# Hybrid transformer block with differential attention, retention, cross-attention and gated feed-forward

A Trainium2 kernel in Tile, and a series of changes to it. Each change is traced through the code, then its result is given.

The kernel streams the weights, except the last 512 rows of `w_down`, through `plan`, a list of chunks of 128 x 1024 values: SyncE loads a chunk into `raw`, ScalarE and VectorE split it into `hi` and `lo`, and TensorE multiplies it with three matmuls per product in `mm3`. For each chunk `run_plan` runs its `early` calls, loads and splits ahead, runs its `before` calls, then `c["use"]`, then `c["evac"]`, and then, where `c["side"]` is set, `step_side()`, which advances each generator in `side` by one `yield`. Those generators carry the work between the big products: memory statistics, input transposes, attention heads, norms and the residual transpose. The phases are memory, mixing, cross-attention and feed-forward; each opens its own SBUF pool, while accumulators use two PSUM pools, `ps_acc` and `ps_aux`, of four banks each. The framework derives the semaphores from the order in which the code emits reads and writes of each tile.

## The inputs

The reference program's inputs, by name, type and shape:

~~~text
x: float32 [1, 512, 2048]
mem: float32 [1, 256, 2048]
norm_mix_g: float32 [1, 2048]
w_in: float32 [1, 2048, 6144]
lambda_q1: float32 [1, 128]
lambda_k1: float32 [1, 128]
lambda_q2: float32 [1, 128]
lambda_k2: float32 [1, 128]
da_subln_g: float32 [1, 256]
w_o: float32 [1, 2048, 2048]
norm_x_g: float32 [1, 2048]
norm_mem_g: float32 [1, 2048]
w_xq: float32 [1, 2048, 2048]
w_xk: float32 [1, 2048, 2048]
w_xv: float32 [1, 2048, 2048]
w_xo: float32 [1, 2048, 2048]
norm_ffn_g: float32 [1, 2048]
w_gate: float32 [1, 2048, 5632]
w_up: float32 [1, 2048, 5632]
w_down: float32 [1, 5632, 2048]
norm_f_g: float32 [2048]
~~~

## The kernel

This version passes the check below.

~~~python
import math
from contextlib import ExitStack
import numpy as np
import concourse.bass as bass
import concourse.tile as tile
from concourse import mybir
from concourse.masks import make_identity
from concourse._compat import with_exitstack
F32 = mybir.dt.float32
F32R = mybir.dt.float32r
I32 = mybir.dt.int32
AF = mybir.ActivationFunctionType
ALU = mybir.AluOpType
AX = mybir.AxisListType
PSUM = bass.MemoryType.PSUM
DRAM = bass.MemoryType.DRAM
P = 128
D = 2048
KT = D // P
T = 512
NT = T // P
MEM = 256
MT = MEM // P
HEADS = 4
DFF = 5632
NB = DFF // 512
EPS = 1e-6
LAM_INIT = 0.8 - 0.6 * math.exp(-0.3 * 0)
C_DQ, C_DK, C_DV, C_RQ, C_RK, C_RV, C_RG = 0, 1024, 2048, 3072, 3584, 4096, 5120
SM = 128 ** -0.5
SX = 512 ** -0.5
LOADS_AHEAD = 6
SPLITS_AHEAD = 3
G_MIX, G_X, G_FFN, G_SUB, G_LAM = 0, 16, 32, 48, 50
NG = 54
def alibi_table():
    slopes = (2.0 ** (-8.0 * np.arange(1, HEADS + 1) / HEADS)).astype(np.float32)
    q = np.arange(P)[:, None]
    u = np.arange(T)[None, :]
    dist = q + (T - P) - u
    out = np.where(dist[None] >= 0, -slopes[:, None, None].astype(np.float64) * dist[None], -1e30)
    return (out / SM).astype(np.float32)
def decay_table():
    lg = np.log(1.0 - 2.0 ** (-5.0 - np.arange(HEADS))).astype(np.float32).astype(np.float64)
    j = np.arange(P)[:, None]
    t = np.arange(-P, T)[None, :]
    e = t - j
    out = np.where(e[None] >= 0, np.exp(lg[:, None, None] * np.maximum(e, 0)[None]), 0.0)
    return (out * SM).astype(np.float32)
@with_exitstack
def hybrid_block_kernel(ctx, tc, x, mem, norm_mix_g, w_in, lq1, lk1, lq2, lk2, subln_g, w_o, norm_x_g,
                        norm_mem_g, w_xq, w_xk, w_xv, w_xo, norm_ffn_g, w_gate, w_up, w_down, norm_f_g,
                        alibi, decay, out):
    nc = tc.nc
    x, mem, w_in, w_o = x[0], mem[0], w_in[0], w_o[0]
    w_xq, w_xk, w_xv, w_xo = w_xq[0], w_xk[0], w_xv[0], w_xo[0]
    w_gate, w_up, w_down, out = w_gate[0], w_up[0], w_down[0], out[0]
    ctx.enter_context(tc.manual_schedule())
    const = ctx.enter_context(tc.tile_pool(name="const", bufs=1))
    res = ctx.enter_context(tc.tile_pool(name="res", bufs=1))
    wp = ctx.enter_context(tc.tile_pool(name="wp", bufs=1))
    dram = ctx.enter_context(tc.tile_pool(name="dram", bufs=1, space=DRAM))
    ps_acc = ctx.enter_context(tc.tile_pool(name="ps_acc", bufs=4, space=PSUM))
    ps_aux = ctx.enter_context(tc.tile_pool(name="ps_aux", bufs=4, space=PSUM))
    def acc(name="acc"):
        return ps_acc.tile([P, 512], F32, tag="acc", name=name)
    def aux(name="aux"):
        return ps_aux.tile([P, 512], F32, tag="aux", name=name)
    phase = ExitStack()
    mp = phase.enter_context(tc.tile_pool(name="mp", bufs=1))
    ident = const.tile([P, P], F32, name="ident")
    make_identity(nc, ident)
    ones = const.tile([P, P], F32, name="ones")
    nc.vector.memset(ones, 1.0)
    gmrow = mp.tile([KT, P], F32, name="gmrow")
    nc.scalar.dma_start(out=gmrow, in_=norm_mem_g[0].rearrange("(k p) -> k p", p=P))
    grow = mp.tile([NG, P], F32, name="grow")
    for at, g in ((G_MIX, norm_mix_g), (G_X, norm_x_g), (G_FFN, norm_ffn_g)):
        nc.gpsimd.dma_start(out=grow[at:at + KT, :], in_=g[0].rearrange("(k p) -> k p", p=P))
    nc.gpsimd.dma_start(out=grow[G_SUB:G_SUB + 2, :], in_=subln_g[0].rearrange("(k p) -> k p", p=P))
    for n, v in enumerate((lq1, lk1, lq2, lk2)):
        nc.gpsimd.dma_start(out=grow[G_LAM + n:G_LAM + n + 1, :], in_=v)
    gm_ps = aux("gm_ps")
    nc.tensor.transpose(gm_ps[:, :KT], gmrow, ident[:KT, :KT])
    gm = const.tile([P, KT], F32, name="gm")
    nc.vector.tensor_copy(gm, gm_ps[:, :KT])
    gc = const.tile([P, NG], F32, name="gc")
    lam2 = const.tile([P, 2], F32, name="lam2")
    elam = const.tile([P, 2], F32, name="elam")
    lam = const.tile([P, 1], F32, name="lam")
    gsub = const.tile([P, 2], F32, name="gsub")
    def gains():
        g_ps = aux("g_ps")
        nc.tensor.transpose(g_ps[:, :NG], grow, ident[:NG, :NG])
        nc.vector.tensor_copy(gc, g_ps[:, :NG])
        for n in range(2):
            a = G_LAM + 2 * n
            nc.vector.tensor_tensor(out=lam2[:, n:n + 1], in0=gc[:, a:a + 1], in1=gc[:, a + 1:a + 2], op=ALU.mult)
        nc.vector.tensor_scalar(out=gsub, in0=gc[:, G_SUB:G_SUB + 2], scalar1=float(1.0 - LAM_INIT), scalar2=None,
                                op0=ALU.mult)
        yield
        l_ps = aux("l_ps")
        nc.tensor.matmul(l_ps[:, :2], ones, lam2, start=True, stop=True)
        nc.scalar.activation(elam, l_ps[:, :2], AF.Exp)
        nc.vector.scalar_tensor_tensor(out=lam, in0=elam[:, 0:1], scalar=float(LAM_INIT), in1=elam[:, 1:2],
                                       op0=ALU.add, op1=ALU.subtract)
    def tmp():
        return wp.tile([P, T], F32, tag="tmp", name="tmp", bufs=2)
    def split(hi, lo, src, scale=None):
        if scale is None:
            nc.scalar.copy(hi, src)
            nc.vector.tensor_tensor(out=lo, in0=src, in1=hi.bitcast(F32), op=ALU.subtract)
        else:
            nc.scalar.activation(hi, src, AF.Copy, scale=scale)
            nc.vector.scalar_tensor_tensor(out=lo, in0=src, scalar=scale, in1=hi.bitcast(F32),
                                           op0=ALU.mult, op1=ALU.subtract)
    def mm3(out_ap, lhs, rhs, first, last):
        (lh, ll), (rh, rl) = lhs, rhs
        nc.tensor.matmul(out_ap, lh, rh, start=first, stop=False)
        nc.tensor.matmul(out_ap, lh, rl, start=False, stop=False)
        nc.tensor.matmul(out_ap, ll, rh, start=False, stop=last)
    def rsqrt(dst, ss, n, pool):
        w = dst.shape[-1]
        v = pool.tile([P, w], F32, tag="rs_v", name="rs_v")
        nh = pool.tile([P, w], F32, tag="rs_h", name="rs_h")
        y = pool.tile([P, w], I32, tag="rs_y", name="rs_y")
        t = pool.tile([P, w], F32, tag="rs_t", name="rs_t")
        nc.vector.tensor_scalar(out=v, in0=ss, scalar1=1.0 / n, scalar2=EPS, op0=ALU.mult, op1=ALU.add)
        nc.vector.tensor_scalar(out=y, in0=v.bitcast(I32), scalar1=-0.5, scalar2=1597463007.0,
                                op0=ALU.mult, op1=ALU.add)
        nc.vector.tensor_scalar(out=nh, in0=v, scalar1=-0.5, scalar2=None, op0=ALU.mult)
        yf = y.bitcast(F32)
        for it in range(3):
            nc.vector.tensor_tensor(out=t, in0=yf, in1=yf, op=ALU.mult)
            nc.vector.tensor_tensor(out=t, in0=t, in1=nh, op=ALU.mult)
            nc.vector.scalar_tensor_tensor(out=dst if it == 2 else yf, in0=t, scalar=1.5, in1=yf,
                                           op0=ALU.add, op1=ALU.mult)
    def across(dst, cols):
        n = cols.shape[-1]
        dg = tmp()
        for t in range(n):
            nc.vector.tensor_scalar(out=dg[:, t * P:(t + 1) * P], in0=ident, scalar1=cols[:, t:t + 1], scalar2=None,
                                    op0=ALU.mult)
        yield
        b_ps = aux("b_ps")
        for t in range(n):
            nc.tensor.matmul(b_ps[:, t * P:(t + 1) * P], ones, dg[:, t * P:(t + 1) * P], start=True, stop=True)
        yield
        nc.vector.tensor_copy(dst, b_ps[:, :n * P])
    def token_sums(dst, sq):
        s_ps = aux("s_ps")
        n = dst.shape[-1]
        for t in range(n):
            nc.tensor.matmul(s_ps[:, t:t + 1], sq[:, t * P:(t + 1) * P], ones[:, 0:1], start=True, stop=True)
        nc.vector.tensor_copy(dst, s_ps[:, :n])
    plan = []
    raws, halves, side = {}, {}, []
    count = {"load": 0, "split": 0, "acc": 0}
    def load(i):
        raw = wp.tile([P, 1024], F32, tag="raw", name="raw", bufs=4)
        raws[i] = raw
        for view, src in plan[i]["src"](raw):
            nc.sync.dma_start(out=view, in_=src)
    def halve(i):
        raw = raws.pop(i)
        hi = wp.tile([P, 1024], F32R, tag="hi", name="hi", bufs=3)
        lo = wp.tile([P, 1024], F32R, tag="lo", name="lo", bufs=3)
        split(hi, lo, raw)
        halves[i] = (hi, lo)
    def step_side():
        for g in list(side):
            if next(g, "end") == "end":
                side.remove(g)
    def drain():
        while side:
            step_side()
    def load_more(upto):
        while count["load"] < min(upto, len(plan)):
            load(count["load"])
            count["load"] += 1
    def split_more(upto):
        while count["split"] < min(upto, len(plan)):
            halve(count["split"])
            count["split"] += 1
    def run_plan():
        for i, c in enumerate(plan):
            for f in c["early"]:
                f()
            load_more(i + LOADS_AHEAD)
            split_more(i + SPLITS_AHEAD)
            for f in c["before"]:
                f()
            c["use"](*halves.pop(i))
            if c["evac"] is not None:
                c["evac"]()
            if c["side"]:
                step_side()
            if c["hook"] is not None:
                side.append(c["hook"]())
    def add(src, use, evac, hook):
        plan.append({"src": src, "use": use, "evac": evac, "hook": hook, "early": [], "before": [], "side": True})
    def cols_chunk(w, k0, nk, *pieces):
        width = sum(n for _, n in pieces)
        def srcs(raw):
            v = raw.rearrange("p (k n) -> p k n", k=nk)
            at = 0
            for c0, n in pieces:
                yield v[:, :, at:at + n], w[k0:k0 + nk * P, c0:c0 + n].rearrange("(k p) n -> p k n", p=P)
                at += n
        assert nk * width == 1024
        return srcs
    def order(nk, nbanks, last):
        return [(a, b) for a in range(nbanks if last else nk) for b in range(nk if last else nbanks)]
    def feature_major(w, pieces, nk_total, rhs_of, n_moving, finish, hook=None, row0=0, bank=acc):
        width = sum(n for _, n in pieces)
        nk = 1024 // width
        nout = width // P
        banks = {}
        for k0 in range(0, nk_total, nk):
            last = k0 + nk >= nk_total
            def use(hi, lo, k0=k0, last=last):
                rhs = [rhs_of(k0 + kk) for kk in range(nk)]
                for a, b in order(nk, nout, last):
                    kk, o = (b, a) if last else (a, b)
                    if k0 == 0 and kk == 0:
                        banks[o] = bank(name="fm")
                    c = kk * width + o * P
                    mm3(banks[o][:, :n_moving], (hi[:, c:c + P], lo[:, c:c + P]), rhs[kk],
                        k0 + kk == 0, k0 + kk == nk_total - 1)
            add(cols_chunk(w, row0 + k0 * P, nk, *pieces), use,
                (lambda: [finish(o, banks[o]) for o in range(nout)]) if last else None, hook if last else None)
    def token_major(w, pieces, nk_total, lhs_of, ntok, finish, hook=None, row0=0):
        width = sum(n for _, n in pieces)
        nk = 1024 // width
        banks = {}
        for k0 in range(0, nk_total, nk):
            last = k0 + nk >= nk_total
            def use(hi, lo, k0=k0, last=last):
                for a, b in order(nk, ntok, last):
                    kk, t = (b, a) if last else (a, b)
                    if k0 == 0 and kk == 0:
                        banks[t] = acc(name="tm")
                    c = kk * width
                    mm3(banks[t][:, :width], lhs_of(k0 + kk, t), (hi[:, c:c + width], lo[:, c:c + width]),
                        k0 + kk == 0, k0 + kk == nk_total - 1)
            add(cols_chunk(w, row0 + k0 * P, nk, *pieces), use,
                (lambda: [finish(t, banks[t]) for t in range(ntok)]) if last else None, hook if last else None)
    xT = [res.tile([P, T], F32, name=f"xT{k}") for k in range(KT)]
    ah = [res.tile([P, T], F32R, name=f"ah{k}") for k in range(KT)]
    al = [res.tile([P, T], F32R, name=f"al{k}") for k in range(KT)]
    ssq = const.tile([P, T], F32, name="ssq")
    rx = const.tile([P, NT], F32, name="rx")
    xk_d = dram.tile([HEADS * P, 4 * MEM], F32, name="xk_d")
    h_d = dram.tile([HEADS * MEM, D], F32, name="h_d")
    def act_rhs(k):
        return ah[k], al[k]
    def act_lhs(k, t):
        return ah[k][:, t * P:(t + 1) * P], al[k][:, t * P:(t + 1) * P]
    mh = [mp.tile([P, MEM], F32R, name=f"mh{k}") for k in range(KT)]
    ml = [mp.tile([P, MEM], F32R, name=f"ml{k}") for k in range(KT)]
    ss_m = mp.tile([P, MT, 4], F32, name="ss_m")
    rm = mp.tile([P, MT], F32, name="rm")
    rm_bc = mp.tile([P, MEM], F32, name="rm_bc")
    def load_mem(g):
        for t in range(MT):
            nc.sync.dma_start(out=xT[MT * g + t], in_=mem[t * P:(t + 1) * P, g * 512:(g + 1) * 512])
    def turn_mem(k0):
        m_ps = aux("m_ps")
        for k2 in range(2):
            for t in range(MT):
                c = (k0 + k2) % 4 * P
                nc.tensor.transpose(m_ps[:, (k2 * MT + t) * P:(k2 * MT + t + 1) * P],
                                    xT[MT * (k0 // 4) + t][:, c:c + P], ident)
        for k2 in range(2):
            k = k0 + k2
            split(mh[k], ml[k], m_ps[:, k2 * MEM:(k2 + 1) * MEM], gm[:, k:k + 1])
    def start():
        load_mem(0)
        load_more(2)
        load_mem(1)
        load_more(4)
        load_mem(2)
        load_mem(3)
        turn_mem(0)
        split_more(1)
    def mem_stats():
        for g in range(4):
            for t in range(MT):
                junk = tmp()
                nc.scalar.activation(junk, xT[MT * g + t], AF.Square, accum_out=ss_m[:, t, g:g + 1])
            yield
        sm2 = mp.tile([P, MT], F32, name="sm2")
        nc.vector.tensor_reduce(out=sm2, in_=ss_m, op=ALU.add, axis=AX.X)
        rsqrt(rm, sm2, D, mp)
        yield
        yield from across(rm_bc, rm)
        yield
    def mem_rhs(k):
        return mh[k], ml[k]
    xv = {}
    def plan_memory(h):
        def fin_v(o, ps):
            if o == 0:
                xv[h] = (mp.tile([P, 4, MEM], F32R, tag="xvh", name="xvh", bufs=1),
                         mp.tile([P, 4, MEM], F32R, tag="xvl", name="xvl", bufs=1))
            split(xv[h][0][:, o, :], xv[h][1][:, o, :], ps[:, :MEM])
        def fin_k(o, ps):
            kst = mp.tile([P, MEM], F32, tag="kst", name="kst", bufs=4)
            nc.vector.tensor_tensor(out=kst, in0=ps[:, :MEM], in1=rm_bc, op=ALU.mult)
            nc.sync.dma_start(out=xk_d[h * P:(h + 1) * P, o * MEM:(o + 1) * MEM], in_=kst)
        feature_major(w_xv, [(h * 512, 512)], KT, mem_rhs, MEM, fin_v)
        feature_major(w_xk, [(h * 512, 512)], KT, mem_rhs, MEM, fin_k)
        for c0 in range(0, D, 512):
            def fin_h(t, ps, c0=c0):
                hst = mp.tile([P, 512], F32, tag="hst", name="hst", bufs=3)
                nc.scalar.activation(hst, ps, AF.Copy, scale=rm[:, t:t + 1])
                r0 = h * MEM + t * P
                nc.scalar.dma_start(out=h_d[r0:r0 + P, c0:c0 + 512], in_=hst)
            def lhs(k, t):
                return xv[h][0][:, k, t * P:(t + 1) * P], xv[h][1][:, k, t * P:(t + 1) * P]
            token_major(w_xo, [(c0, 512)], 4, lhs, MT, fin_h, row0=h * 512)
    ss_x = mp.tile([P, NT, 8], F32, name="ss_x")
    def prepare_x():
        yield from mem_stats()
        yield from gains()
        stages = {}
        def fetch(g):
            stages[g] = mp.tile([P, NT, 256], F32, tag="stage", name="x_st", bufs=2)
            nc.sync.dma_start(out=stages[g], in_=x[:, g * 256:(g + 1) * 256].rearrange("(t p) c -> p t c", p=P))
        fetch(0)
        yield
        yield
        for g in range(8):
            st = stages.pop(g)
            if g < 7:
                fetch(g + 1)
            banks = []
            for kk in range(2):
                t_ps = aux("xt_ps")
                for t in range(NT):
                    nc.tensor.transpose(t_ps[:, t * P:(t + 1) * P], st[:, t, kk * P:(kk + 1) * P], ident)
                banks.append(t_ps)
                yield
                nc.vector.tensor_copy(xT[g * 2 + kk], banks[kk])
            for t in range(NT):
                junk = tmp()
                nc.scalar.activation(junk[:, :256], st[:, t, :], AF.Square, accum_out=ss_x[:, t, g:g + 1])
                if t % 2:
                    yield
        sx4 = mp.tile([P, NT], F32, name="sx4")
        nc.vector.tensor_reduce(out=sx4, in_=ss_x, op=ALU.add, axis=AX.X)
        rsqrt(rx, sx4, D, mp)
        yield
        r_bc = mp.tile([P, T], F32, name="r_bc")
        yield from across(r_bc, rx)
        yield
        for k in range(KT):
            xn = tmp()
            nc.vector.tensor_tensor(out=xn, in0=xT[k], in1=r_bc, op=ALU.mult)
            yield
            split(ah[k], al[k], xn, gc[:, G_MIX + k:G_MIX + k + 1])
            yield
    live = {}
    pool = {}
    def half_pair(tag, shape, bufs=1):
        return (pool[0].tile(shape, F32R, tag=tag + "h", name=tag + "h", bufs=bufs),
                pool[0].tile(shape, F32R, tag=tag + "l", name=tag + "l", bufs=bufs))
    def sub(pair, *idx):
        return pair[0][idx], pair[1][idx]
    def plan_values(h):
        def fin_v(t, ps):
            if t == 0:
                live["v", h] = half_pair("v", [P, NT, 256])
            split(*sub(live["v", h], slice(None), t), ps[:, :256])
        def fin_vg(t, ps):
            fin_v(t, ps)
            if t == 0:
                live["g", h] = pool[0].tile([P, NT, 256], F32, tag="gate", name="gate", bufs=1)
            nc.scalar.activation(live["g", h][:, t, :], ps[:, 256:], AF.Silu)
        if h < 4:
            token_major(w_in, [(C_DV + h * 256, 256)], KT, act_lhs, NT, fin_v)
        else:
            r = h - 4
            token_major(w_in, [(C_RV + r * 256, 256), (C_RG + r * 256, 256)], KT, act_lhs, NT, fin_vg)
    def plan_qk(h):
        def fin_diff(o, ps):
            if o == 0:
                live["qk", h] = half_pair("qk", [P, 4, T])
            split(*sub(live["qk", h], slice(None), o), ps)
        if h < 4:
            feature_major(w_in, [(C_DQ + h * 256, 256), (C_DK + h * 256, 256)], KT, act_rhs, T, fin_diff,
                          hook=lambda: diff_head(h))
        else:
            r = h - 4
            feature_major(w_in, [(C_RQ + r * P, P), (C_RK + r * P, P)], KT, act_rhs, T, fin_diff,
                          hook=lambda: ret_head(h))
    def head_norm(om, ss):
        rs = pool[0].tile([P, NT], F32, tag="rs", name="rs", bufs=1)
        rsqrt(rs, ss, 256, pool[0])
        return rs
    def to_mixed(h, om, scale):
        mx = half_pair("mx", [P, 2, T])
        live["mx", h] = mx
        banks = []
        for e in range(2):
            t_ps = aux("mx_ps")
            for t in range(NT):
                nc.tensor.transpose(t_ps[:, t * P:(t + 1) * P], om[:, t, e * P:(e + 1) * P], ident)
            banks.append(t_ps)
        yield
        for e in range(2):
            split(mx[0][:, e, :], mx[1][:, e, :], banks[e], scale(e))
    def diff_head(h):
        qk = live["qk", h]
        tab = pool[0].tile([P, 640], F32, tag="tab", name="tab", bufs=1)
        nc.sync.dma_start(out=tab[:, :T], in_=alibi[h])
        om = pool[0].tile([P, NT, 256], F32, tag="om", name="om", bufs=1)
        ss = pool[0].tile([P, NT], F32, tag="ss", name="ss", bufs=1)
        stage = {}
        def scores(i):
            nk = max(256, (i + 1) * P)
            banks = []
            for c in range(2):
                s_ps = aux("s_ps")
                mm3(s_ps[:, :nk], sub(qk, slice(None), c, slice(i * P, (i + 1) * P)),
                    sub(qk, slice(None), 2 + c, slice(0, nk)), True, True)
                banks.append(s_ps)
            stage["s", i] = banks
        def exps(i):
            n = (i + 1) * P
            e = pool[0].tile([P, 2, (P, 2 * P, T, T)[i]], F32, tag=("e3", "e1", "gate", "e3")[i], name="e", bufs=1)
            st = pool[0].tile([P, 8], F32, tag="st", name="st", bufs=4)
            for c in range(2):
                nc.vector.tensor_tensor_reduce(out=e[:, c, :n], in0=stage["s", i][c][:, :n], in1=tab[:, T - n:T],
                                               op0=ALU.add, op1=ALU.max, scale=SM, scalar=-3e38,
                                               accum_out=st[:, c:c + 1])
            nc.vector.tensor_scalar(out=st[:, 2:4], in0=st[:, 0:2], scalar1=-1.0, scalar2=None, op0=ALU.mult)
            for c in range(2):
                nc.scalar.activation(e[:, c, :n], e[:, c, :n], AF.Exp, bias=st[:, 2 + c:3 + c],
                                     accum_out=st[:, 4 + c:5 + c])
            stage["e", i] = (e, st)
        def combine(i):
            n = (i + 1) * P
            e, st = stage["e", i]
            nc.vector.reciprocal(st[:, 6:8], st[:, 4:6])
            nc.vector.tensor_scalar(out=e[:, 1, :n], in0=e[:, 1, :n], scalar1=st[:, 7:8], scalar2=lam,
                                    op0=ALU.mult, op1=ALU.mult)
            nc.vector.scalar_tensor_tensor(out=e[:, 0, :n], in0=e[:, 0, :n], scalar=st[:, 6:7],
                                           in1=e[:, 1, :n], op0=ALU.mult, op1=ALU.subtract)
        def turn(i):
            e, _ = stage.pop(("e", i))
            t_ps = aux("at_ps")
            for j in range(i + 1):
                nc.tensor.transpose(t_ps[:, j * P:(j + 1) * P], e[:, 0, j * P:(j + 1) * P], ident)
            stage["t", i] = t_ps
        def halve_weights(i):
            n = (i + 1) * P
            stage["a", i] = half_pair("at" if i % 2 else "at0", [P, n])
            split(*stage["a", i], stage.pop(("t", i))[:, :n])
        def values(i):
            v, at = live["v", h], stage.pop(("a", i))
            o_ps = aux("o_ps")
            for j in range(i + 1):
                mm3(o_ps[:, :256], sub(at, slice(None), slice(j * P, (j + 1) * P)), sub(v, slice(None), j),
                    j == 0, j == i)
            stage["o", i] = o_ps
        def collect(i):
            o_ps = stage.pop(("o", i))
            nc.scalar.copy(om[:, i, :], o_ps[:, :256])
            junk = tmp()[:, :256]
            nc.scalar.activation(junk, o_ps[:, :256], AF.Square, accum_out=ss[:, i:i + 1])
        steps = ((0, scores), (3, turn), (5, values), (1, exps), (2, combine), (4, halve_weights), (6, collect))
        for n in range(NT + 6):
            for late, f in steps:
                if 0 <= n - late < NT:
                    f(n - late)
            yield
        rs = head_norm(om, ss)
        for t in range(NT):
            nc.vector.tensor_scalar(out=om[:, t, :], in0=om[:, t, :], scalar1=rs[:, t:t + 1], scalar2=None,
                                    op0=ALU.mult)
        yield
        yield from to_mixed(h, om, lambda e: gsub[:, e:e + 1])
    def ret_head(h):
        qk = live["qk", h]
        tab = pool[0].tile([P, 640], F32, tag="tab", name="tab", bufs=1)
        nc.sync.dma_start(out=tab, in_=decay[h - 4])
        om = pool[0].tile([P, NT, 256], F32, tag="om", name="om", bufs=1)
        ss = pool[0].tile([P, NT], F32, tag="ss", name="ss", bufs=1)
        rts, all_banks, outs = [], [], []
        for p in range(2):
            nj = 2 * p + 2
            i0 = p * 256
            banks = []
            for j in range(nj):
                if j % 2 == 0:
                    banks.append(aux("rs_ps"))
                mm3(banks[-1][:, (j % 2) * 256:(j % 2 + 1) * 256], sub(qk, slice(None), 1, slice(j * P, (j + 1) * P)),
                    sub(qk, slice(None), 0, slice(i0, i0 + 256)), True, True)
            all_banks.append(banks)
        yield
        for p in range(2):
            nj = 2 * p + 2
            i0 = p * 256
            st = pool[0].tile([P, nj, 256], F32, tag=("e1", "e3")[p], name="rst", bufs=1)
            rt = half_pair("at" if p else "at0", [P, nj, 256])
            for j in range(nj):
                a = i0 - j * P + P
                nc.vector.tensor_tensor(out=st[:, j, :], in0=all_banks[p][j // 2][:, (j % 2) * 256:(j % 2 + 1) * 256],
                                        in1=tab[:, a:a + 256], op=ALU.mult)
            yield
            split(rt[0], rt[1], st)
            rts.append(rt)
            yield
        while ("g", h) not in live:
            yield
        yield
        v = live["v", h]
        for p in range(2):
            o_ps = aux("ro_ps")
            for ii in range(2):
                i = 2 * p + ii
                for j in range(i + 1):
                    mm3(o_ps[:, ii * 256:(ii + 1) * 256], sub(rts[p], slice(None), j, slice(ii * P, (ii + 1) * P)),
                        sub(v, slice(None), j), j == 0, j == i)
            outs.append(o_ps)
        yield
        for p in range(2):
            nc.scalar.copy(om[:, 2 * p:2 * p + 2, :], outs[p].rearrange("p (i c) -> p i c", i=2))
            for ii in range(2):
                junk = tmp()[:, :256]
                nc.scalar.activation(junk, outs[p][:, ii * 256:(ii + 1) * 256], AF.Square,
                                     accum_out=ss[:, 2 * p + ii:2 * p + ii + 1])
        rs = head_norm(om, ss)
        gate = live["g", h]
        for t in range(NT):
            nc.vector.scalar_tensor_tensor(out=om[:, t, :], in0=om[:, t, :], scalar=rs[:, t:t + 1],
                                           in1=gate[:, t, :], op0=ALU.mult, op1=ALU.mult)
        yield
        yield from to_mixed(h, om, lambda e: None)
    def plan_wo(h, done=None):
        for c0 in range(0, D, 512):
            def fin(o, ps, c0=c0):
                k = c0 // P + o
                nc.vector.tensor_tensor(out=xT[k], in0=xT[k], in1=ps, op=ALU.add)
                if done is not None:
                    done(k)
            feature_major(w_o, [(c0, 512)], 2, lambda k: sub(live["mx", h], slice(None), k), T, fin, row0=h * 256)
    prep = {"done": KT, "ready": 0, "gen": None}
    def prepare(at):
        prep.update(done=0, ready=0)
        for k in range(KT):
            while prep["ready"] <= k:
                yield
            split(ah[k], al[k], xT[k], gc[:, at + k:at + k + 1])
            prep["done"] = k + 1
            square(k)
            if k % 2:
                yield
        yield
        st4 = wp.tile([P, NT], F32, tag="st4", name="st4", bufs=1)
        token_sums(st4, ssq)
        yield
        rsqrt(rx, st4, D, wp)
    def square(k):
        if k == 0:
            nc.scalar.activation(ssq, xT[k], AF.Square)
        else:
            sq = tmp()
            nc.scalar.activation(sq, xT[k], AF.Square)
            nc.vector.tensor_tensor(out=ssq, in0=ssq, in1=sq, op=ALU.add)
    def start_prepare(at):
        prep["gen"] = prepare(at)
        side.append(prep["gen"])
        next(prep["gen"])
    def prepared_rhs(k):
        while prep["done"] <= k:
            next(prep["gen"])
        return ah[k], al[k]
    marks = []
    def plan_xq(h):
        def fin(o, ps):
            if o == 0:
                live["xq"] = half_pair("xq", [P, 4, T])
            split(*sub(live["xq"], slice(None), o), ps)
        def fetch():
            live["raw"] = pool[0].tile([P, 4, MEM], F32, tag="xe", name="xkr", bufs=1)
            nc.sync.dma_start(out=live["raw"].rearrange("p o m -> p (o m)"), in_=xk_d[h * P:(h + 1) * P, :])
        def halve_keys():
            live["xk"] = half_pair("xk", [P, 4, MEM])
            split(*live["xk"], live["raw"])
        feature_major(w_xq, [(h * 512, 512)], KT, prepared_rhs, T, fin, hook=lambda: cross_head(h))
        marks.append((len(plan) - 3, fetch))
        marks.append((len(plan) - 1, halve_keys))
    def cross_head(h):
        xk = live["xk"]
        xq = live["xq"]
        banks = []
        for i in range(NT):
            if i % 2 == 0:
                banks.append(aux("xs_ps"))
            for d in range(4):
                mm3(banks[-1][:, (i % 2) * MEM:(i % 2 + 1) * MEM], sub(xq, slice(None), d, slice(i * P, (i + 1) * P)),
                    sub(xk, slice(None), d), d == 0, d == 3)
        yield
        sc = pool[0].tile([P, 5, NT], F32, tag="xst", name="xst", bufs=1)
        nc.vector.tensor_scalar(out=sc[:, 0, :], in0=rx, scalar1=float(SX), scalar2=None, op0=ALU.mult)
        e = pool[0].tile([P, NT, MEM], F32, tag="xe", name="xe", bufs=1)
        for b in range(2):
            nc.vector.tensor_reduce(out=sc[:, 1, 2 * b:2 * b + 2], in_=banks[b].rearrange("p (i m) -> p i m", i=2),
                                    op=ALU.max, axis=AX.X)
        nc.vector.scalar_tensor_tensor(out=sc[:, 2, :], in0=sc[:, 1, :], scalar=-1.0, in1=sc[:, 0, :],
                                       op0=ALU.mult, op1=ALU.mult)
        for i in range(NT):
            nc.scalar.activation(e[:, i, :], banks[i // 2][:, (i % 2) * MEM:(i % 2 + 1) * MEM], AF.Exp,
                                 scale=sc[:, 0, i:i + 1], bias=sc[:, 2, i:i + 1], accum_out=sc[:, 3, i:i + 1])
        yield
        nc.vector.reciprocal(sc[:, 4, :], sc[:, 3, :])
        for i in range(NT):
            nc.vector.tensor_scalar(out=e[:, i, :], in0=e[:, i, :], scalar1=sc[:, 4, i:i + 1], scalar2=None,
                                    op0=ALU.mult)
        banks = []
        for m in range(MT):
            t_ps = aux("xt_ps")
            for i in range(NT):
                nc.tensor.transpose(t_ps[:, i * P:(i + 1) * P], e[:, i, m * P:(m + 1) * P], ident)
            banks.append(t_ps)
        yield
        pt = live["pt"]
        for m in range(MT):
            split(*sub(pt, slice(None), h * MT + m), banks[m])
        live["pt_done"] = h
    def pt_rhs(k):
        while live["pt_done"] < k // MT:
            step_side()
        return sub(live["pt"], slice(None), k)
    def plan_xo():
        for c0 in range(0, D, 512):
            def fin(o, ps, c0=c0):
                k = c0 // P + o
                nc.vector.tensor_tensor(out=xT[k], in0=xT[k], in1=ps, op=ALU.add)
                prep["ready"] = k + 1
            feature_major(h_d, [(c0, 512)], HEADS * MT, pt_rhs, T, fin)
    turns = [0]
    def alternate():
        turns[0] += 1
        return (acc, aux)[turns[0] % 2 == 0]
    def plan_gate(b):
        def fin(o, ps):
            t = tmp()
            nc.vector.tensor_tensor(out=t, in0=ps, in1=live["r_bc"], op=ALU.mult)
            s = pool[0].tile([P, T], F32, tag=f"gs{o}", name="gs", bufs=1)
            nc.scalar.activation(s, t, AF.Silu)
            nc.vector.tensor_tensor(out=s, in0=s, in1=live["r_bc"], op=ALU.mult)
            live["s", o] = s
        feature_major(w_gate, [(b * 512, 512)], KT, prepared_rhs, T, fin, bank=alternate())
    def plan_up(b):
        def fin(o, ps):
            if o == 0:
                live["a"] = half_pair("a", [P, 4, T])
            s = live["s", o]
            nc.vector.tensor_tensor(out=s, in0=ps, in1=s, op=ALU.mult)
            split(*sub(live["a"], slice(None), o), s)
        feature_major(w_up, [(b * 512, 512)], KT, prepared_rhs, T, fin, bank=alternate())
    def plan_down(b):
        for c0 in range(0, D, 512):
            def fin(o, ps, c0=c0):
                k = c0 // P + o
                nc.vector.tensor_tensor(out=xT[k], in0=xT[k], in1=ps, op=ALU.add)
                prep["ready"] = k + 1
            feature_major(w_down, [(c0, 512)], 4, lambda k: sub(live["a"], slice(None), k), T, fin, row0=b * 512,
                          bank=alternate())
    def last_weights():
        raw = {}
        def fetch(j):
            raw[j] = wp.tile([P, 1024], F32, tag="raw", name="raw", bufs=4)
            r0, c0 = (NB - 1) * 512 + j % 2 * 256, j // 2 * 512
            nc.sync.dma_start(out=raw[j].rearrange("p (k n) -> p k n", k=2),
                              in_=w_down[r0:r0 + 256, c0:c0 + 512].rearrange("(k p) n -> p k n", p=P))
        fetch(0)
        fetch(1)
        yield
        for j in range(KT // 2):
            for kk in range(2):
                split(ah[2 * j + kk], al[2 * j + kk], raw[j][:, kk * 512:(kk + 1) * 512])
            if j + 2 < KT // 2:
                fetch(j + 2)
            yield
    def turn_residual():
        live["y"] = [pool[0].tile([P, D], F32, name=f"y{t}") for t in range(NT)]
        for k0 in range(0, KT, 4):
            banks = []
            for t in range(NT):
                t_ps = acc("y_ps")
                for k in range(4):
                    nc.tensor.transpose(t_ps[:, k * P:(k + 1) * P], xT[k0 + k][:, t * P:(t + 1) * P], ident)
                banks.append(t_ps)
            yield
            for t in range(NT):
                nc.vector.tensor_copy(live["y"][t][:, k0 * P:k0 * P + 512], banks[t])
        for c in range(4):
            nc.gpsimd.dma_start(out=xT[c], in_=norm_f_g[c * 512:(c + 1) * 512].partition_broadcast(P))
    def finish():
        a = live["a"]
        for t in range(NT):
            y = live["y"][t]
            ss = wp.tile([P, 4], F32, tag="yss", name="yss", bufs=2)
            banks = [(aux if t % 2 else acc)("y") for c in range(4)]
            for u, v in order(4, 4, t > 0):
                k, c = (v, u) if t else (u, v)
                w = 4 * c + k
                mm3(banks[c], (a[0][:, k, t * P:(t + 1) * P], a[1][:, k, t * P:(t + 1) * P]), (ah[w], al[w]),
                    k == 0, k == 3)
            gained = [xT[4 + (4 * t + c) % 12] for c in range(4)]
            for c in range(4):
                yc = y[:, c * 512:(c + 1) * 512]
                nc.vector.tensor_tensor(out=yc, in0=yc, in1=banks[c], op=ALU.add)
                sq = tmp()
                nc.scalar.activation(sq, yc, AF.Square, accum_out=ss[:, c:c + 1])
                nc.vector.tensor_tensor(out=gained[c], in0=yc, in1=xT[c], op=ALU.mult)
            s1 = wp.tile([P, 1], F32, tag="ys1", name="ys1", bufs=2)
            nc.vector.tensor_reduce(out=s1, in_=ss, op=ALU.add, axis=AX.X)
            rsqrt(rx[:, t:t + 1], s1, D, wp)
            for c in range(4):
                if c % 2:
                    nc.scalar.activation(gained[c], gained[c], AF.Copy, scale=rx[:, t:t + 1])
                else:
                    nc.vector.tensor_scalar(out=gained[c], in0=gained[c], scalar1=rx[:, t:t + 1], scalar2=None,
                                            op0=ALU.mult)
                nc.sync.dma_start(out=out[t * P:(t + 1) * P, c * 512:(c + 1) * 512], in_=gained[c])
    def new_phase(name):
        def begin():
            phase.close()
            pool[0] = phase.enter_context(tc.tile_pool(name=name, bufs=1))
        return begin
    def before(f):
        marks.append((len(plan), f))
    for h in range(HEADS):
        plan_memory(h)
    before(drain)
    before(new_phase("mix"))
    for h in range(8):
        plan_qk(h)
        plan_values(h)
        if h >= 1:
            plan_wo(h - 1)
            if h < 7:
                for c in plan[-4:]:
                    c["side"] = False
    before(drain)
    before(lambda: start_prepare(G_X))
    plan_wo(7, lambda k: prep.update(ready=k + 1))
    before(new_phase("cross"))
    def begin_cross():
        live["pt"] = half_pair("pt", [P, HEADS * MT, T])
        live["pt_done"] = -1
    before(begin_cross)
    for h in range(HEADS):
        plan_xq(h)
    before(lambda: start_prepare(G_FFN))
    plan_xo()
    def begin_ffn():
        live["r_bc"] = pool[0].tile([P, T], F32, name="r_bc")
    def spread():
        while prep["gen"] in side:
            step_side()
        side.append(across(live["r_bc"], rx))
    before(new_phase("ffn"))
    before(begin_ffn)
    plan_gate(0)
    marks.append((len(plan) - 5, spread))
    plan_up(0)
    for b in range(1, NB):
        plan_gate(b)
        plan_down(b - 1)
        plan_up(b)
    marks.append((len(plan) - 9, lambda: side.append(last_weights())))
    marks.append((len(plan) - 8, lambda: side.insert(0, turn_residual())))
    for i, f in marks:
        plan[i]["before"].append(f)
    for n in range(1, KT // 2):
        plan[n - 1]["early"].append(lambda n=n: turn_mem(2 * n))
    plan[5]["early"].append(lambda: side.append(prepare_x()))
    start()
    run_plan()
    drain()
    finish()
    phase.close()
_INS = ['x', 'mem', 'norm_mix_g', 'w_in', 'lambda_q1', 'lambda_k1', 'lambda_q2', 'lambda_k2', 'da_subln_g', 'w_o',
        'norm_x_g', 'norm_mem_g', 'w_xq', 'w_xk', 'w_xv', 'w_xo', 'norm_ffn_g', 'w_gate', 'w_up', 'w_down',
        'norm_f_g']
_OUTS = [((1, T, D), 'float32')]
def kernel(**inputs):
    import concourse.bacc as _bacc
    from concourse.bass_utils import run_bass_kernel_spmd as _run
    nc = _bacc.Bacc("TRN2", target_bir_lowering=False, num_devices=1)
    arrays, args = {}, []
    given = {name: np.ascontiguousarray(inputs[name]) for name in _INS}
    given["alibi"] = alibi_table()
    given["decay"] = decay_table()
    for name, a in given.items():
        arrays[f"in_{name}_dram"] = a
        args.append(nc.dram_tensor(f"in_{name}_dram", a.shape, mybir.dt.from_np(a.dtype), kind="ExternalInput").ap())
    for i, (shape, dtype) in enumerate(_OUTS):
        dt = mybir.dt.from_np(np.dtype(dtype))
        args.append(nc.dram_tensor(f"out_{i}_dram", shape, dt, kind="ExternalOutput").ap())
    with tile.TileContext(nc) as tc:
        hybrid_block_kernel(tc, *args)
    r = _run(nc, [arrays], core_ids=[0])
    got = tuple(r.results[0][f"out_{i}_dram"] for i in range(len(_OUTS)))
    return got[0]
~~~

## The check

Each version is built for the chip and then run in the instruction-level simulator with its race detector on. The run must end, and the outputs must be finite and agree with the reference within bounds. A version can fail by a data race (a PSUM bank conflict among them), a semaphore race, a deadlock, NaN or inf, wrong values, a read of memory that it has not written, or a refusal by the build. The simulator fills memory that was never written with NaN and refuses most reads of bytes that still belong to an earlier tile. Tile gives a tile its slot at its first write; tiles of one tag take their slots in the order in which the code first writes them, while other ready work may be reordered; a deadlock over slots is found when the kernel is built.

## Change 1, to the kernel above

~~~diff
--- before.py
+++ after.py
@@ -717,17 +717,17 @@
                 nc.vector.tensor_tensor(out=yc, in0=yc, in1=banks[c], op=ALU.add)
                 sq = tmp()
                 nc.scalar.activation(sq, yc, AF.Square, accum_out=ss[:, c:c + 1])
-                nc.vector.tensor_tensor(out=gained[c], in0=yc, in1=xT[c], op=ALU.mult)
+                nc.vector.tensor_tensor(out=yc, in0=yc, in1=xT[c], op=ALU.mult)
             s1 = wp.tile([P, 1], F32, tag="ys1", name="ys1", bufs=2)
             nc.vector.tensor_reduce(out=s1, in_=ss, op=ALU.add, axis=AX.X)
             rsqrt(rx[:, t:t + 1], s1, D, wp)
             for c in range(4):
+                yc = y[:, c * 512:(c + 1) * 512]
                 if c % 2:
-                    nc.scalar.activation(gained[c], gained[c], AF.Copy, scale=rx[:, t:t + 1])
+                    nc.scalar.activation(yc, yc, AF.Copy, scale=rx[:, t:t + 1])
                 else:
-                    nc.vector.tensor_scalar(out=gained[c], in0=gained[c], scalar1=rx[:, t:t + 1], scalar2=None,
-                                            op0=ALU.mult)
-                nc.sync.dma_start(out=out[t * P:(t + 1) * P, c * 512:(c + 1) * 512], in_=gained[c])
+                    nc.vector.tensor_scalar(out=yc, in0=yc, scalar1=rx[:, t:t + 1], scalar2=None, op0=ALU.mult)
+                nc.sync.dma_start(out=out[t * P:(t + 1) * P, c * 512:(c + 1) * 512], in_=yc)
     def new_phase(name):
         def begin():
             phase.close()
~~~

The change makes `finish` multiply by the gain, scale and send each output block in place in the `y` tiles instead of in `gained`, which reuses `xT[4]` to `xT[15]`. Two things are to be checked: whether the `AF.Square` activation reads `yc` before the gain product overwrites it, and whether each `y` tile keeps its slot until its output DMAs have read it, across `phase.close()`.

`finish` emits, for each block, the add into `yc` on VectorE, then `nc.scalar.activation(sq, yc, AF.Square, accum_out=ss[:, c:c + 1])` on ScalarE, then the product with `out=yc` on VectorE. The product writes bytes that the activation reads, and the framework records that as a write-after-read, so VectorE waits for ScalarE and `ss` sums values without the gain. Product and scale write exactly the elements they read, so no shifted overlap arises. `xT[c]` is only read here; its gain DMA is emitted at the end of `turn_residual`, which runs to its end before `finish`.

`live["y"]` holds four tiles, `y0` to `y3`, each with its own slot, and iteration `t` touches only `y{t}`. The 4 x 4 blocks are each added, multiplied, scaled and read by one DMA, and nothing writes a block after its DMA. A tile's release depends on all its accessors, the four DMAs included, and no tile is made after `phase.close()`. The list `gained` is still built but emits nothing, so every block leaves intact.

Verdict: it passes the check.

Result: the version passed the check.

## Change 2, to the kernel above

~~~diff
--- before.py
+++ after.py
@@ -768,7 +768,7 @@
     before(new_phase("ffn"))
     before(begin_ffn)
     plan_gate(0)
-    marks.append((len(plan) - 5, spread))
+    marks.append((len(plan) - 3, spread))
     plan_up(0)
     for b in range(1, NB):
         plan_gate(b)
@@ -780,7 +780,7 @@
         plan[i]["before"].append(f)
     for n in range(1, KT // 2):
         plan[n - 1]["early"].append(lambda n=n: turn_mem(2 * n))
-    plan[5]["early"].append(lambda: side.append(prepare_x()))
+    plan[KT // 2]["early"].append(lambda: side.append(prepare_x()))
     start()
     run_plan()
     drain()
~~~

The change moves the `spread` mark from five chunks before the end of `plan_gate(0)` to three, and queues `prepare_x` at chunk `KT // 2` instead of chunk 5. Two things are to be checked: whether `across` writes `live["r_bc"]` before the `fin` of `plan_gate(0)` reads it, and whether `rm_bc` is written before the first head's `fin_k` reads it.

`plan_gate(0)` has 8 chunks, two k-tiles each. With `len(plan) - 3` the `across` generator joins `side` before the sixth, so its diagonals come after chunk six, its matmuls after seven and its copy after eight. `run_plan` calls `c["evac"]()` before `step_side()`, so `fin` reads `live["r_bc"]` ahead of its first write. That is a fault, but it lies in the last phase.

Head 0 takes plan chunks 0 to 7 for `w_xv` and 8 to 15 for `w_xk`, and `fin_k` is the evac of chunk 15. `KT // 2` is 8, so `prepare_x` makes its first step after chunk 8. Steps 1 to 4 are the groups of `mem_stats`, step 5 is `rsqrt(rm, sm2, D, mp)`, step 6 the diagonals, step 7 the matmuls, step 8 the copy into `rm_bc`.

Step 8 falls after chunk 15, behind that chunk's evac. The first `kst` product therefore reads `rm_bc` while no instruction has written it. Chunk 15 precedes the gate, so this read is met first.

Verdict: it reads memory that it has not written, or goes out of bounds.

Result: the version read memory that it had not written, or went out of bounds.

~~~text
RuntimeError: Attempt to read data for sbuf tensor rm_bc_190 (id: 100) accessed memory that's uninitialized
~~~

## Change 3, to the kernel above

~~~diff
--- before.py
+++ after.py
@@ -768,19 +768,19 @@
     before(new_phase("ffn"))
     before(begin_ffn)
     plan_gate(0)
-    marks.append((len(plan) - 5, spread))
+    marks.append((len(plan) - 1, spread))
     plan_up(0)
     for b in range(1, NB):
         plan_gate(b)
         plan_down(b - 1)
         plan_up(b)
     marks.append((len(plan) - 9, lambda: side.append(last_weights())))
-    marks.append((len(plan) - 8, lambda: side.insert(0, turn_residual())))
+    marks.append((len(plan) - 8, lambda: side.append(turn_residual())))
     for i, f in marks:
         plan[i]["before"].append(f)
     for n in range(1, KT // 2):
         plan[n - 1]["early"].append(lambda n=n: turn_mem(2 * n))
-    plan[5]["early"].append(lambda: side.append(prepare_x()))
+    plan[KT // 2]["early"].append(lambda: side.append(prepare_x()))
     start()
     run_plan()
     drain()
~~~

The change moves `spread` to the last chunk of `plan_gate(0)`, appends `turn_residual` to `side` instead of inserting it first, and queues `prepare_x` at chunk `KT // 2`. Two things are to be checked: whether the first head's `fin_k` reads `rm_bc` only after `across` has written it, and whether the `fin` of `plan_gate(0)` reads `live["r_bc"]` only after `across` has written it.

`prepare_x` takes its first step after chunk 8, and its eighth writes `rm_bc`, after chunk 15 and behind the evac that runs `fin_k`. `spread` appends `across` before the last gate chunk, so the first step comes after that chunk's `fin` has read `live["r_bc"]`. Both reads precede their writes, but they surface only in a run, and the build comes first.

The second step of `across` makes `b_ps = aux("b_ps")` after the first chunk of `plan_up(0)`. `alternate()` gives `acc` to `plan_gate(0)` and `aux` to `plan_up(0)`, so that chunk has opened four `fm` banks, all of `ps_aux`. `b_ps` waits for one of them. They are released only after `fin` in the eighth up chunk, which needs the matmuls of up chunks two to eight.

Under `tc.manual_schedule()` those matmuls stand behind the `b_ps` matmul, and the Trainium skill's "TensorE: Matmul & The Clock Gate" states that matmuls start in program order. Up chunks two to four keep the three `hi` slots, chunk five's split waits, and the four `raw` slots stay full. The circle is closed.

Verdict: it deadlocks.

Result: the version deadlocked.

~~~text
DeadlockException: Deadlock detected!
Tile b_ps_11759 (needed by I-11760, InstMatmult from kernel.py::147) is waiting for a slot of tag 'aux' of pool 'ps_aux' (bufs=4); all of that tag's slots are held by fm_11731, fm_11735, fm_11739, fm_11743.
Tile hi_11797 (needed by I-11799, InstTensorCopy from kernel.py::111) is waiting for a slot of tag 'hi' (without tag= or offset=, a tile's tag is its name) of pool 'wp' (bufs=3); all of that tag's slots are held by hi_11672, hi_11727, hi_11766.
Tile raw_11825 (needed by I-11826, InstDMACopy from kernel.py::163) is waiting for a slot of tag 'raw' (without tag= or offset=, a tile's tag is its name) of pool 'wp' (bufs=4); all of that tag's slots are held by raw_11670, raw_11725, raw_11764, raw_11795.
[cut]
~~~

## Change 4, to the kernel above

~~~diff
--- before.py
+++ after.py
@@ -768,7 +768,7 @@
     before(new_phase("ffn"))
     before(begin_ffn)
     plan_gate(0)
-    marks.append((len(plan) - 5, spread))
+    marks.append((len(plan) - 3, spread))
     plan_up(0)
     for b in range(1, NB):
         plan_gate(b)
~~~

The change moves the mark that runs `spread` from five chunks before the end of `plan_gate(0)` to three chunks before it. Two things are to be checked: whether `prepare` has written the final `rx` before `across` reads it, and whether the steps of `across` that `step_side` takes reach the copy into `live["r_bc"]` before the `fin` of `plan_gate(0)` reads that tile.

`spread` loops on `while prep["gen"] in side:` with `step_side()`, so `prepare` runs to its end, and its last statement is `rsqrt(rx, st4, D, wp)`. Only after that loop is `across(live["r_bc"], rx)` appended to `side`. Its first read of `rx` follows the final write, so this place holds.

`plan_gate(0)` has 16 k-tiles at two per chunk, so 8 chunks, and `len(plan) - 3` is the sixth. `across` yields twice: diagonals after chunk six, the `b_ps` matmuls after chunk seven, `nc.vector.tensor_copy(dst, b_ps[:, :n * P])` after chunk eight. In chunk eight `run_plan` calls `c["evac"]()` before `step_side()`. Thus `fin` emits the product with `in1=live["r_bc"]` before that copy, and the framework holds the copy behind the read.

`begin_ffn` only names the tile and writes nothing. Its pool takes the space that `phase.close()` freed from "cross", where `half_pair("pt", ...)` made `pth` as the first tile, just as `r_bc` is the first tile of "ffn", so the product reads bytes of that earlier tile, and the simulator refuses the read.

Verdict: it reads memory that it has not written, or goes out of bounds.

Result: the version read memory that it had not written, or went out of bounds.

~~~text
RuntimeError: Attempt to read data for sbuf tensor r_bc_11428 (id: 1362) accessed memory that's potentially conflicting with
  - pth_9423 (line 366, id: 1162)
~~~
